# A change to a kernel

A Trainium2 kernel in Tile. Each change is traced through the code before it is run; then its result is given, and at the end why.

## The inputs

From the reference program:

~~~python
D_MODEL = 1024
BATCH = 1
SEQ = 1024
DEPTH = 1
DEC_BATCH = 8
DEC_SEQ = 8
PAST_LEN = 512
PAGE_SIZE = 128
N_BRANCH = 4
MIX_W = D_MODEL // 4
SB_HEADS = 4
SB_HD = MIX_W // SB_HEADS
SB_BLOCK = 128
SB_BIAS_INIT = -7.0
CONV_W = 3
RW_HD = 64
RW_HEADS = MIX_W // RW_HD
RW_DECAY_LORA = 32
RW_A_LORA = 32
RW_G_LORA = 64
RW_COLS = 3 * MIX_W + RW_DECAY_LORA + RW_A_LORA + RW_G_LORA
RW_GN_EPS = 64e-5
CHUNK = 128
SGU_GROUPS = 4
SGU_GD = MIX_W // SGU_GROUPS
N_MEM = 256
X_HEADS = 4
X_HD = D_MODEL // X_HEADS
D_FF = 4 * D_MODEL
ALPHA = (2 * DEPTH) ** 0.25
BETA = (8 * DEPTH) ** -0.25
LN_EPS = 1e-5
OFF_B = 3 * MIX_W
OFF_C = 6 * MIX_W
OFF_D = OFF_C + RW_COLS
IN_COLS = OFF_D + 2 * MIX_W
kernel_name = 'stickbreak_conv_rwkv7_sgu_hybrid_step'
~~~

The reference program's inputs, by name, type and shape:

~~~text
x_prompt: float32 [1, 1024, 1024]
x_sample: float32 [8, 8, 1024]
mem_prompt: float32 [1, 256, 1024]
cache_k: float32 [1, 40, 128, 4, 64]
cache_v: float32 [1, 40, 128, 4, 64]
page_table: int32 [8, 4]
cache_mem_k: float32 [1, 8, 256, 4, 256]
cache_mem_v: float32 [1, 8, 256, 4, 256]
state_conv: float32 [1, 8, 2, 256]
state_wkv: float32 [1, 8, 4, 64, 64]
state_shift: float32 [1, 8, 896]
w_in: float32 [1, 1024, 2944]
sb_bias: float32 [1, 4]
w_gate: float32 [1, 1024, 4096]
b_gate: float32 [1, 4096]
w_branch: float32 [1, 4, 256, 1024]
w_o: float32 [1, 1024, 1024]
conv_w: float32 [1, 3, 256]
rw_mu: float32 [1, 896]
rw_w0: float32 [1, 256]
rw_w2: float32 [1, 32, 256]
rw_a0: float32 [1, 256]
rw_a2: float32 [1, 32, 256]
rw_g2: float32 [1, 64, 256]
rw_kk: float32 [1, 256]
rw_ka: float32 [1, 256]
rw_rk: float32 [1, 4, 64]
rw_gn_g: float32 [1, 256]
rw_gn_b: float32 [1, 256]
sgu_ln_g: float32 [1, 256]
sgu_ln_b: float32 [1, 256]
sgu_ws: float32 [1, 4, 128, 128]
sgu_b: float32 [1, 4, 128]
w_mq: float32 [1, 1024, 1024]
w_mk: float32 [1, 1024, 1024]
w_mv: float32 [1, 1024, 1024]
w_mo: float32 [1, 1024, 1024]
w_up: float32 [1, 1024, 4096]
w_down: float32 [1, 4096, 1024]
ln1_g: float32 [1, 1024]
ln1_b: float32 [1, 1024]
ln2_g: float32 [1, 1024]
ln2_b: float32 [1, 1024]
ln3_g: float32 [1, 1024]
ln3_b: float32 [1, 1024]
~~~

## The kernel

This version passes the check below. Parts that the changes do not touch are left out, as marked.

~~~python
from contextlib import ExitStack
import numpy as np
import concourse.bass as bass
import concourse.tile as tile
from concourse import mybir
F32 = mybir.dt.float32
F32R = mybir.dt.float32r
I32 = mybir.dt.int32
AF = mybir.ActivationFunctionType
ALU = mybir.AluOpType
AX = mybir.AxisListType
PSUM = bass.MemoryType.PSUM
DRAM = bass.MemoryType.DRAM
T = 1088
NP = 1024
CH = ((0, 384), (384, 384), (768, 320))
DEC = float(np.exp(-0.5))
ALPHA = float(2.0 ** 0.25)
C_BG, C_CONV, C_MU, C_W0, C_A0, C_KK, C_KA, C_RK, C_GNG, C_GNB, C_SB = 0, 32, 38, 45, 47, 49, 51, 53, 55, 57, 59
NVEC = 63
CTEMPS = 7
ABUFS = 5
HR = (slice(0, 64), slice(64, 128))
def sv(a, x):
    return a.rearrange("p (s x) -> p s x", x=x)
class Kern:
    def __init__(self, ctx, tc, I, O, dbg=None):
        self.ctx, self.tc, self.nc, self.I, self.O, self.dbg = ctx, tc, tc.nc, I, O, dbg
        self.wk2 = False
    def pool(self, name, bufs=1, **kw):
        if kw.get("space") is not DRAM:
            kw["reuse_waits"] = "tile"
        return self.tc.tile_pool(name=name, bufs=bufs, **kw)
    def g(self, name, shape=None, pool=None, dtype=F32):
        return (pool or self.gp).tile(shape or [128, 1152], dtype, name=name, tag="g")
    def mm_ps(self, name="mm"):
        self.mmi += 1
        return self.mmp[self.mmi // 2 % len(self.mmp)].tile([128, 512], F32, name=name, tag="mm")
    def wk_ps(self, name="wk", tag="wk"):
        return self.psw.tile([128, 512], F32, name=name, tag=tag, bufs=2 if tag == "wk" and self.wk2 else None)
    def act_tables(self, *after):
        ld = self.nc.scalar.preload_act_table_set("natural_log_exp_and_others")
        for a in after:
            self.tc.add_manual_dep(ld.ins, a.ins.name, mybir.DependencyInfo(mybir.DependencyClass.NoSync, mybir.DependencyReason.DATA),
                                   reason="the functions before it are in another set")
    def split_w(self, src, eng=None, pool=None):
        nc = self.nc
        ph, pl = pool or (self.whi, self.wlo)
        raw = self.wraw.tile([128, 1024], F32, name="wraw", tag="raw")
        nc.sync.dma_start(raw, src)
        hi = ph.tile([128, 1024], F32R, name="whi", tag="hi")
        lo = pl.tile([128, 1024], F32R, name="wlo", tag="lo")
        nc.scalar.copy(hi, raw)
        (eng or self.lo_eng).tensor_sub(lo, raw, hi.bitcast(F32))
        return hi, lo
    def gemm_b(self, ps, n, w, x, kts=8, first=True, last=True):
        nc = self.nc
        steps = []
        for kt in range(kts):
            (wh, wl), (xh, xl) = w(kt), x(kt)
            steps += [(wh, xh), (wh, xl), (wl, xh)]
        for i, (a, b) in enumerate(steps):
            nc.tensor.matmul(ps[:, :n], a, b, start=first and i == 0, stop=last and i == len(steps) - 1)
    def gemm_a(self, ps, n, t, act, w, kts=8):
        nc = self.nc
        steps = []
        for kt in range(kts):
            ah, al = act(kt, t)
            wh, wl = w(kt)
            steps += [(ah, wh), (ah, wl)] if t == 8 else [(ah, wh), (al, wh), (ah, wl)]
        for i, (a, b) in enumerate(steps):
            nc.tensor.matmul(ps[:, :n], a, b, start=i == 0, stop=i == len(steps) - 1)
    @staticmethod
    def chunk_act(hi, lo):
        def f(kt, t):
            c, o = (2, 256) if t == 8 else (t // 3, (t % 3) * 128)
            return hi[c][:, kt, o:o + 128], (None if t == 8 else lo[c][:, kt, o:o + 128])
        return f
    def split_act(self, ps, hi, lo, c, kt, off, n):
        nc = self.nc
        nc.scalar.copy(hi[c][:, kt, off:off + n], ps)
        nc.vector.tensor_sub(lo[c][:, kt, off:off + n], ps, hi[c][:, kt, off:off + n].bitcast(F32))
        e = off + n
        if c == 2 and e == 320:
            nc.vector.tensor_copy(hi[2][:, kt, 320:384], lo[2][:, kt, 256:320].bitcast(F32))
    def run(self):
        tc, nc, I, O = self.tc, self.nc, self.I, self.O
        ctx = self.ctx
        const = ctx.enter_context(self.pool("const"))
        self.dr = ctx.enter_context(self.pool("scratch", space=DRAM))
        self.mmp, self.mmi = [ctx.enter_context(self.pool("psd", 2, space=PSUM))], 0
        self.wraw = ctx.enter_context(self.pool("wraw", 2))
        s_w = ExitStack()
        self.whi = s_w.enter_context(self.pool("whi", 2))
# ... lines 95 to 97 left out
        ident = self.ident = const.tile([128, 128], F32, name="ident")
        vec = self.vec = const.tile([128, NVEC], F32, name="vec")
        eps = self.eps = const.tile([128, 4], F32, name="eps")
        s_x = ExitStack()
        xp = s_x.enter_context(self.pool("xp", side="right"))
        self.xhi = [xp.tile([128, 8, 384], F32R, name=f"xhi{c}") for c in range(3)]
        self.xlo = [xp.tile([128, 8, 384 if c < 2 else 320], F32R, name=f"xlo{c}") for c in range(3)]
        self.xact = self.chunk_act(self.xhi, self.xlo)
        nc.sync.dma_start(vec, I["vec"])
        nc.sync.dma_start(ident, I["ident"])
        nc.vector.memset(eps[:, 0:1], 1e-5)
        nc.vector.memset(eps[:, 1:2], 64e-5)
        nc.vector.memset(eps[:, 2:3], 1.0)
        self.hC = self.dr.tile([128, 7, 1097], F32, name="hC")
        self.hD = self.dr.tile([128, 9, 512], F32, name="hD")
        self.qk = self.dr.tile([4, 128, T], F32, name="qk")
        self.vA = self.dr.tile([2, 128, 1152], F32, name="vA")
        self.br = [self.dr.tile([2, 128, T], F32, name=f"br{i}") for i in range(4)]
        self.mkv = self.dr.tile([2, 128, 2048], F32, name="mkv")
        self.bonus = self.dr.tile([128, 2, T], F32, name="bonus")
        self.x1d = self.dr.tile([9, 128, 1024], F32, name="x1d")
        s_db = ExitStack()
        self.db = s_db.enter_context(self.pool("db", 3))
        s_c = ExitStack()
        self.tp = s_c.enter_context(self.pool("ctemps", 1, side="right"))
        cc = s_c.enter_context(self.pool("cC", side="right"))
        self.psw = s_c.enter_context(self.pool("psc", 1, space=PSUM))
        self.psa = s_c.enter_context(self.pool("psa", 1, space=PSUM))
# ... lines 126 to 134 left out
        self.lo_eng = nc.vector
        s_a = ExitStack()
        dp = s_a.enter_context(self.pool("dD", side="right"))
        self.gp = s_a.enter_context(self.pool("gA", 6, side="right"))
        self.ab = s_a.enter_context(self.pool("aslots", ABUFS, side="right"))
        ca = s_a.enter_context(self.pool("cA", side="right"))
        self.psw = s_a.enter_context(self.pool("psA", 1, space=PSUM))
        self.branch_d(dp)
        self.branch_a(ca)
        with self.pool("memx") as mp:
            self.mem_kv(mp)
        s_a.close()
        s_m = ExitStack()
        self.mp = s_m.enter_context(self.pool("mixp", 16))
        s_pw = ExitStack()
        self.pw = s_pw.enter_context(self.pool("pw", 3))
        self.psw = s_m.enter_context(self.pool("psg", 3, space=PSUM))
        self.lo_eng = nc.vector
        mix = self.gates()
        s_x.close()
        s_pw.close()
        s_act = ExitStack()
        self.ap = s_act.enter_context(self.pool("act", 3, side="right"))
        act = self.split_mix(mix)
        s_m.close()
        s_w.close()
        self.mmp.append(ctx.enter_context(self.pool("psd2", 2, space=PSUM)))
        self.psw = ctx.enter_context(self.pool("psw2", 4, space=PSUM))
        self.rest(act)
        s_act.close()
    def load_x(self, c):
        nc, I = self.nc, self.I
        n = CH[c][1]
        for k in range(8):
            rv = self.ct("xraw").rearrange("p r n -> p (r n)")[:, :n]
            nc.sync.dma_start(rv, I[f"x{c}"][:, k, :])
            nc.scalar.copy(self.xhi[c][:, k, :n], rv)
            nc.vector.tensor_sub(self.xlo[c][:, k, :n], rv, self.xhi[c][:, k, :n].bitcast(F32))
        if c == 2:
            nc.vector.tensor_copy(self.xhi[2][:, :, 320:384], self.xlo[2][:, :, 256:320].bitcast(F32))
    def h_tile(self, src, chunks=(0, 1, 2), w=None):
        hi, lo = w or self.split_w(src)
        for c in chunks:
            c0, n = CH[c]
            ps = self.mm_ps()
            self.gemm_b(ps, n, lambda kt: (hi[:, kt * 128:kt * 128 + 128], lo[:, kt * 128:kt * 128 + 128]),
                        lambda kt: (self.xhi[c][:, kt, :n], self.xlo[c][:, kt, :n]))
            yield c, c0, n, ps
    def h_a(self):
        nc, I, O = self.nc, self.I, self.O
        for m in range(4):
            st = self.g("stA", pool=self.db)
            st8 = self.g("st8", pool=self.db) if m < 2 else None
            for c, c0, n, ps in self.h_tile(I["w_in"][7 + m]):
                nc.scalar.copy(st[:, c0:c0 + n], ps[:, :n])
            if m < 2:
                nc.gpsimd.dma_start(self.qk[m], st[:, :T])
# ... lines 192 to 211 left out
    def sb_chunk(self, ps, w, bias, carry, mask):
        nc = self.nc
        z, e = (self.ab.tile([128, 512], F32, name=x, tag=x) for x in ("z", "e"))
# ... lines 215 to 225 left out
        nc.vector.tensor_tensor_scan(rev, rev, rev, carry if carry is not None else 0.0, op0=ALU.add, op1=ALU.max)
# ... lines 227 to 229 left out
    def transpose_sb(self, blocks):
        nc = self.nc
        dst = self.ab.tile([128, 4, 128], F32, name="wT", tag="wT")
        nb, rows = len(blocks), blocks[0].shape[-1]
        ps = self.psw.tile([128, 512], F32, name="wtp", tag="wtp", bufs=2)
        for j, b in enumerate(blocks):
            nc.tensor.transpose(ps[:rows, j * 128:j * 128 + 128], b, self.ident)
        nc.vector.tensor_copy(dst[:rows, :nb, :], ps[:rows, :nb * 128].rearrange("p (j q) -> p j q", q=128))
        return dst
    def branch_a(self, ca):
        nc, I = self.nc, self.I
        am = ca.tile([128, 387], F32, name="am")
        nc.sync.dma_start(am, I["amask"])
        pt = ca.tile([128, 40], I32, name="pt")
        nc.sync.dma_start(pt, I["page_table"])
        ptf = ca.tile([128, 40], F32, name="ptf")
        nc.vector.tensor_copy(ptf, pt)
        nc.vector.tensor_scalar(ptf[:, 0:32], ptf[:, 0:32], 128.0, am[:, 384:385], op0=ALU.mult, op1=ALU.add)
        nc.vector.tensor_scalar(ptf[:, 32:40], ptf[:, 32:40], 32.0, am[:, 385:386], op0=ALU.mult, op1=ALU.add)
        rows = ca.tile([128, 40], I32, name="rows")
        nc.vector.tensor_copy(rows, ptf)
        pairs, own = [], []
        for pr in range(2):
            qT, kT, v = self.g("qT"), self.g("kT"), self.g("v", [128, 9, 128])
            nc.sync.dma_start(qT[:, :T], self.qk[pr])
            nc.sync.dma_start(kT[:, :T], self.qk[2 + pr])
            nc.sync.dma_start(v.rearrange("p a b -> p (a b)"), self.vA[pr])
            nc.scalar.mul(qT[:, :T], qT[:, :T], 0.125)
            pairs.append((qT, kT, v))
            qb = ca.tile([128, 8, 2, 8], F32, name=f"qb{pr}")
            nc.gpsimd.memset(qb, 0.0)
            for hh in range(2):
                nc.vector.tensor_copy(qb[HR[hh], :, hh, :], sv(qT[HR[hh], NP:T], 8))
            kv = ca.tile([128, 192], F32, name=f"kv{pr}")
            nc.vector.tensor_copy(kv[:, 0:64], kT[:, NP:T])
            nc.vector.tensor_copy(kv[0:64, 64:192], v[0:64, 8, :])
            own.append((qb.rearrange("p s h q -> p (s h q)"), kv))
        zs = self.sample_scores(own, rows)
        for pr in range(2):
            if pr == 1:
                self.sample_a(own, zs, am, rows, ca)
            qT, kT, v = pairs[pr]
            for i4 in range(2):
                yo = self.ab.tile([128, 4, 128], F32, name="yo", tag="yo", bufs=1)
                for i in range(4 * i4, 4 * i4 + 4):
                    n = (i + 1) * 128
                    yps = self.wk_ps("yps", "y")
                    carry = [None, None]
                    for o in range(i // 4 * 512, -1, -512):
                        w = min(512, n - o)
                        zps = [self.psw.tile([128, 512], F32, name="z", tag="z", bufs=2) for _ in range(2)]
                        for hh in range(2):
                            nc.tensor.matmul(zps[hh][:, :w], qT[HR[hh], i * 128:i * 128 + 128], kT[HR[hh], o:o + w], start=True, stop=True)
                        for hh in range(2):
                            wt, S = self.sb_chunk(zps[hh][:, :w], w, self.vec[:, C_SB + 2 * pr + hh:C_SB + 2 * pr + hh + 1], carry[hh],
                                                  (i * 128 - o, 128, am[:, 0:128], am[:, 128:256]) if carry[hh] is None else None)
                            first, carry[hh] = carry[hh] is None, S[:, 0:1]
                            wT = self.transpose_sb([wt[:, j * 128:j * 128 + 128] for j in range(w // 128)])
                            for j in range(w // 128):
                                nc.tensor.matmul(yps[:, HR[hh]], wT[:, j, :], v[:, o // 128 + j, HR[hh]], start=first and hh == 0 and j == 0,
                                                 stop=o == 0 and hh == 1 and j == w // 128 - 1)
                    nc.vector.tensor_copy(yo[:, i % 4, :], yps[:, 0:128])
                yT = self.transpose_sb([yo[:, j, :] for j in range(4)])
                nc.gpsimd.dma_start(self.br[0][pr, :, i4 * 512:i4 * 512 + 512], yT.rearrange("p j q -> p (j q)"))
    def gather(self, t, src, rows, j):
        self.nc.gpsimd.indirect_dma_start(t, None, src, bass.IndirectOffsetOnAxis(ap=rows[:, j:j + 1], axis=0))
    def sample_scores(self, own, rows):
        nc, I = self.nc, self.I
        zs = [self.ab.tile([128, 4, 128], F32, name="zs", tag="zs", bufs=2) for _ in range(2)]
        for s4 in range(2):
            zT = self.psw.tile([128, 2, 4, 64], F32, name="zT", tag="d", bufs=1)
            for s in range(4):
                for j in range(4):
                    kp = self.ab.tile([128, 256], F32, name="kp", tag="kp", bufs=4)
# ... lines 304 to 310 left out
    def sample_a(self, own, zss, am, rows, ca):
        nc, I = self.nc, self.I
        wTs, yps = [], []
        for pr in range(2):
            qb, kv = own[pr]
            zs = zss[pr]
            zp = self.psw.tile([128, 512], F32, name="zp", tag="wtp", bufs=2)
# ... lines 318 to 321 left out
            bias = ca.tile([128, 1], F32, name=f"sbb{pr}")
# ... lines 323 to 329 left out
            if pr == 0:
                ysp = self.psw.tile([128, 512], F32, name="ysp", tag="d", bufs=1)
# ... lines 332 to 334 left out
        for s in range(8):
            vp = self.ab.tile([128, 4, 256], F32, name="vp", tag="vp", bufs=1)
# ... lines 337 to 341 left out
        for pr in range(2):
            yo = self.ab.tile([128, 64], F32, name="yos", tag="yos", bufs=2)
# ... lines 344 to 346 left out
    def branch_b(self):
        nc, I, O, db = self.nc, self.I, self.O, self.db
        for pr in range(2):
# ... lines 350 to 353 left out
            stc = self.sm.tile([128, 16], F32, name="stc", tag="stc")
# ... lines 355 to 365 left out
            cv = self.sm.tile([128, 9, 2], F32, name="cv", tag="cv")
# ... lines 367 to 381 left out
    def h_d(self):
        nc, I = self.nc, self.I
        for half in range(2):
            w = [self.split_w(I["w_d"][half * 2 + j]) for j in range(2)]
            wd = lambda kt: tuple(a[:, (kt % 4) * 256:(kt % 4) * 256 + 256] for a in w[kt // 4])
            for t0 in (0, 4, 8):
# ... lines 388 to 398 left out
                P = 128 if t0 < 8 else 64
                nc.gpsimd.dma_start(self.hD[:P, t0:t0 + nt, half * 256:half * 256 + 256], st[:P, :nt])
    def branch_d(self, dp):
        nc, I, O = self.nc, self.I, self.O
        gb = dp.tile([128, 2, 256], F32, name="sgln")
        nc.sync.dma_start(gb.rearrange("p a b -> p (a b)"), I["sgu_ln"])
        sb = dp.tile([128, 8], F32, name="sgub")
        nc.sync.dma_start(sb, I["sgu_b"])
        ws = dp.tile([128, 4, 128], F32, name="ws")
        nc.sync.dma_start(ws.rearrange("p a b -> p (a b)"), I["sgu_ws"])
        w8 = dp.tile([64, 4, 64], F32, name="ws8")
        nc.sync.dma_start(w8.rearrange("p a b -> p (a b)"), I["sgu_ws8"])
        tm = dp.tile([128, 192], F32, name="tmask")
        nc.sync.dma_start(tm, I["tmask"])
        nc.vector.tensor_mul(ws, ws, tm[:, None, 0:128].to_broadcast([128, 4, 128]))
        nc.vector.tensor_mul(w8, w8, tm[0:64, None, 128:192].to_broadcast([64, 4, 64]))
        for t0, nt in ((0, 4), (4, 4), (8, 1)):
            P, w, b0 = (128, ws, 0) if t0 < 8 else (64, w8, 4)
            u, v = (dp.tile([128, 4, 256], F32, name=x, tag=x) for x in ("du", "dv"))
            last = []
            for hf, d in enumerate((u, v)):
                nc.sync.dma_start(d[:P, :nt], self.hD[:P, t0:t0 + nt, hf * 256:hf * 256 + 256])
                last.append(nc.scalar.activation(d[:P, :nt], d[:P, :nt], AF.Gelu_apprx_tanh))
            self.act_tables(*last)
            for t in range(nt):
                self.layer_norm(v[:P, t, :], P, 256, gb[:P, 0, :], gb[:P, 1, :])
            if t0 == 8:
                nc.gpsimd.dma_start(O["chunk_v"], v[0:64, 0, :])
            for g in range(4):
                e = slice(64 * g, 64 * g + 64)
                ps = self.psw.tile([128, 512], F32, name="dg", tag="d", bufs=1)
                pv = ps[:P, 0:64 * nt].rearrange("p (c e) -> p c e", e=64)
                nc.tensor.matmul(pv, w[:, g, :], v[:P, :nt, e], start=True, stop=True)
                nc.vector.scalar_tensor_tensor(u[:P, :nt, e], pv, sb[:P, b0 + g:b0 + g + 1], u[:P, :nt, e], op0=ALU.add, op1=ALU.mult)
            for pr in range(2):
                ps = self.psw.tile([128, 512], F32, name="dtr", tag="d", bufs=1)
                for j in range(nt):
                    nc.tensor.transpose(ps[:, j * 128:j * 128 + P], u[:P, j, 128 * pr:128 * pr + 128], self.ident[:P, :P])
                n = 512 if nt == 4 else 64
                yT = dp.tile([128, 512], F32, name="yTD", tag="yTD", bufs=2)
                nc.scalar.copy(yT[:, :n], ps[:, :n])
                nc.gpsimd.dma_start(self.br[3][pr, :, t0 * 128:t0 * 128 + n], yT[:, :n])
    def layer_norm(self, d, P, n, g, b):
        nc = self.nc
        ng = (n + 511) // 512
        st = self.sm.tile([128, 2, 6], F32, name="bn", tag="bn")
        for i in range(ng):
            nc.vector.bn_stats(st[:P, i, :], d[:, i * 512:min(n, i * 512 + 512)])
        mv = self.sm.tile([128, 2], F32, name="mv", tag="bnmv")
        nc.vector.bn_aggr(mv[:P], st[:P, :ng, :])
        rs = self.sm.tile([128, 3], F32, name="rs", tag="bnrs")
# ... lines 450 to 455 left out
    def ct(self, name, tag="t"):
        return self.tp.tile([128, 2, 264], F32, name=name, tag=tag, bufs=CTEMPS if tag == "t" else 4)
    def cf(self, name, n, tag="t"):
        return self.ct(name, tag).rearrange("p r n -> p (r n)")[:, :2 * n].rearrange("p (r n) -> p r n", n=n)
    def h_c(self, cc):
        nc, I, O = self.nc, self.I, self.O
        sh0 = cc.tile([128, 56], F32, name="sh0")
        shn = cc.tile([128, 7, 9], F32, name="shn")
        nc.sync.dma_start(sh0, I["shift0"])
        st, w = {}, {}
        def head(m):
            st[m] = t = self.g("stC", pool=self.db)
            nc.vector.memset(t[:, 0:1], 0.0)
            nc.vector.tensor_copy(sv(t[:, 1025:1097], 9)[:, :, 0:1], sh0[:, 8 * m:8 * m + 8].rearrange("p (s x) -> p s x", x=1))
        def part(m, chunks):
            smp = sv(st[m][:, 1025:1097], 9)
            for c, c0, n, ps in self.h_tile(None, chunks, w[m]):
                k = min(n, NP - c0)
                nc.scalar.copy(st[m][:, 1 + c0:1 + c0 + k], ps[:, :k])
                if k < n:
                    nc.scalar.copy(smp[:, :, 1:9], sv(ps[:, k:n], 8))
        def tail(m):
            nc.vector.tensor_copy(shn[:, m, 0:1], st[m][:, 1024:1025])
            nc.vector.tensor_copy(shn[:, m, 1:9].rearrange("p (s x) -> p s x", x=1), sv(st[m][:, 1025:1097], 9)[:, :, 8:9])
            nc.gpsimd.dma_start(self.hC[:, m], st[m][:, :1097])
        order = (6, 2, 3, 0, 1, 4, 5)
# ... lines 482 to 496 left out
    def branch_c(self, cc):
        nc, I, O = self.nc, self.I, self.O
        vec = self.vec
        self.cc = cc
        cm = self.cm = cc.tile([128, 648], F32, name="cmask")
        self.lw = cc.tile([128, 256], F32, name="lw")
        self.smask = cc.tile([128, 320], F32, name="smask")
        self.omu = cc.tile([128, 7], F32, name="omu")
# ... lines 505 to 508 left out
        S = cc.tile([128, 2, 64], F32, name="S", tag="S", bufs=2)
        nc.vector.memset(S, 0.0)
        order = (0, 4, 1, 2, 3)
        TT = self.TT = cc.tile([128, 8, 128], F32, name="TT")
# ... lines 513 to 516 left out
        nxt = self.c_pre(order[1])
        for i, c in enumerate(order):
# ... lines 519 to 523 left out
            if c < 4:
                S = self.c_chain(d, S)
# ... lines 526 to 531 left out
    def c_pre(self, c):
        nc, vec, cc = self.nc, self.vec, self.cc
# ... lines 534 to 536 left out
        V = lambda q, pr: vec[:, q + pr:q + pr + 1]
        flat = lambda a: a.rearrange("p r n -> p (r n)")
        by = lambda a: a.rearrange("p r (s x) -> p (r s) x", x=x)
        d = {"c": c, "n": n, "x": x, "ns": ns}
        def shifted(m, k, name, tag="t"):
            raw, xs = self.ct("raw"), self.cf(name, n, tag)
            nc.sync.dma_start(raw[:, :k, :w], self.hC[:, m:m + k, o:o + w])
            for i in range(k):
                mu, om = vec[:, C_MU + m + i:C_MU + m + i + 1], self.omu[:, m + i:m + i + 1]
                if smp:
                    cur, prev, out = sv(raw[:, i, 0:72], 9)[:, :, 1:9], sv(raw[:, i, 0:72], 9)[:, :, 0:8], sv(xs[:, i], 8)
                else:
                    cur, prev, out = raw[:, i, 1:n + 1], raw[:, i, 0:n], xs[:, i]
                nc.scalar.mul(out, prev, mu)
                nc.vector.scalar_tensor_tensor(out, cur, om, out, op0=ALU.mult, op1=ALU.add)
            return xs
        def headsum(a):
            ps = self.wk_ps("hs")
            nc.tensor.matmul(ps[:, :2 * n].rearrange("p (r n) -> p r n", n=n), self.bones, a, start=True, stop=True)
            return ps[:, :2 * n].rearrange("p (r n) -> p r n", n=n)
        xl = shifted(6, 1, "xl")[:, 0]
        tl = d["tl"] = cc.tile([128, 256], F32, name="tl", tag="tl", bufs=3)
# ... lines 559 to 561 left out
        sg, a = self.cf("sg", n), self.cf("aa", n)
        for rows, dst, b in ((slice(0, 32), sg, C_W0), (slice(32, 64), a, C_A0)):
            ps = self.wk_ps("lo")
# ... lines 565 to 573 left out
        pc = d["pc"] = cc.tile([128, 2, 8], F32, name="pc", tag="pc", bufs=2)
# ... lines 575 to 595 left out
        ps = headsum(rn)
        nc.vector.tensor_scalar(rn, ps, 1e-24, None, op0=ALU.max)
        self.rsqrt(rn, self.cf("rs", n), kk, nc.gpsimd)
        at, bh, kh, v = (self.cf(q, n, "v") for q in ("at", "bh", "kh", "v"))
        rt = flat(cc.tile([128, 2, 256], F32, name="rt", tag="rt", bufs=2))[:, :2 * n].rearrange("p (r n) -> p r n", n=n)
# ... lines 601 to 611 left out
        raw = self.ct("raw")
# ... lines 613 to 621 left out
        ps = headsum(r)
        nc.vector.tensor_mul(r, ps, v)
        c0 = NP if smp else 256 * c
        nc.gpsimd.dma_start(self.bonus[:, :, c0:c0 + n], r)
        d.update(at=at, bh=bh, kh=kh, v=v, rt=rt)
        return d
    def rsqrt(self, s, r, out, eng=None):
        nc = self.nc
        eng = eng or nc.vector
        nc.scalar.activation(r, s, AF.Ln)
        nc.scalar.activation(r, r, AF.Exp, scale=-0.5)
        nc.vector.tensor_mul(s, s, r)
        eng.tensor_mul(out, out, r)
        nc.vector.tensor_mul(s, s, r)
        nc.vector.tensor_scalar(s, s, -0.5, 1.5, op0=ALU.mult, op1=ALU.add)
        nc.vector.tensor_mul(out, out, s)
    def c_blocks(self, d):
# ... lines 639 to 641 left out
        at, bh, kh, rt, v = (d[q] for q in ("at", "bh", "kh", "rt", "v"))
        tok = d["tok"] = cc.tile([128, 4, 4, 128], F32, name="tok", tag="tok", bufs=2)
        Mrb = d["Mrb"] = cc.tile([128, 4, 2, 128], F32, name="Mrb", tag="Mrb", bufs=2)
        U = d["U"] = cc.tile([128, 2, 2, 2, 64], F32, name="U", tag="U", bufs=2)
        Y = d["Y"] = cc.tile([128, 2, 256], F32, name="Y", tag="Y", bufs=2)
        L = d["L"] = cc.tile([128, 4, 2, 128], F32, name="L", tag="L", bufs=2)
# ... lines 648 to 651 left out
        for pr in range(2):
            for b in range(nblk):
# ... lines 654 to 658 left out
                g = self.psw.tile([128, 2, 4, 128], F32, name="gr", tag="gr")
# ... lines 660 to 663 left out
                lm = cc.tile([128, 2, 2, 128], F32, name="lm", tag="lm", bufs=2)
# ... lines 665 to 675 left out
    def c_solve(self, d):
        nc, cc, c = self.nc, self.cc, d["c"]
        L = d["L"]
        Ld = self.dr.tile([4, 8, 32, 32], F32, name="Ld", tag=f"Ld{c}")
        Li = cc.tile([128, 32, 32], F32, name="Li", tag="Li")
        Ti = cc.tile([128, 8, 32], F32, name="Ti", tag="Ti")
        tp = cc.tile([128, 8, 32], F32, name="tpr", tag="tpr")
# ... lines 683 to 697 left out
        Td = self.dr.tile([4, 8, 8, 4, 32], F32, name="Td", tag=f"Td{c}")
        for e in range(4):
            nc.sync.dma_start(Td[:, :, :, e, :].rearrange("q i l t -> (q i) l t"), Ti[32 * e:32 * e + 32])
        TT = self.TT
        for q in range(4):
            nc.sync.dma_start(TT[32 * q:32 * q + 32, :, 32 * q:32 * q + 32], Td[q].rearrange("i l e t -> (l e) i t"))
    def c_uw(self, d):
# ... lines 705 to 707 left out
        TT, U, L = self.TT, d["U"], d["L"]
        WT = d["WT"] = cc.tile([128, 2, 256], F32, name="WT", tag="WT")
        work = [(pr, b, 2 * pr + b, d["tok"][:nb, 2 * pr + b, 0]) for pr in range(2) for b in range(nblk)]
        if not smp:
            for pr, b, pb, atok in work:
# ... lines 713 to 716 left out
                e1 = cc.tile([128, 2, 128], F32, name="e1", tag="e1")
# ... lines 718 to 734 left out
    def c_chain(self, d, S):
# ... lines 736 to 740 left out
        S2 = cc.tile([128, 2, 64], F32, name="S", tag="S", bufs=2)
        nc.vector.tensor_mul(S2, S, pc[:, :, 4:5].to_broadcast([128, 2, 64]))
        S = S2
        for kx in range(4):
            b, q, ts = kx // 2, HR[kx % 2], slice(64 * kx, 64 * kx + 64)
            SA = cc.tile([128, 2, 2, 64], F32, name="SA", tag="SA", bufs=2)
            st = self.psa.tile([128, 2, 512], F32, name="st", tag="st")
# ... lines 748 to 751 left out
            tmp = cc.tile([128, 2, 64], F32, name="tmpS", tag="tmpS", bufs=2)
# ... lines 753 to 759 left out
            S2 = cc.tile([128, 2, 64], F32, name="S", tag="S", bufs=2)
# ... lines 761 to 765 left out
            S = S2
        return S
    def c_sample(self, d):
        nc, I, O, cm, cc = self.nc, self.I, self.O, self.cm, self.cc
        tok, Mrb, U, WT, rt, Y, pc = (d[q] for q in ("tok", "Mrb", "U", "WT", "rt", "Y", "pc"))
        for pr in range(2):
# ... lines 772 to 778 left out
            st = self.psa.tile([128, 2, 512], F32, name="sas", tag="st")
            snp = self.psw.tile([128, 2, 4, 128], F32, name="snp", tag="gr")[:, 0].rearrange("p a b -> p (a b)")
            SA = cc.tile([128, 128], F32, name="SAs", tag="SA", bufs=2)
            for hh in range(2):
                R = HR[hh]
# ... lines 784 to 798 left out
    def c_norm(self, d):
        nc, vec, cc, n = self.nc, self.vec, self.cc, d["n"]
        V = lambda q, pr: vec[:, q + pr:q + pr + 1]
        c0 = NP if d["c"] == 4 else 256 * d["c"]
        Y = d["Y"][:, :, :n]
        q, q2 = (cc.tile([128, 2, 2, 128], F32, name=x, tag="lm", bufs=2).rearrange("p a b c -> p (a b c)")[:, :2 * n]
                 .rearrange("p (r n) -> p r n", n=n) for x in ("gnq", "gnr"))
        bo = cc.tile([128, 2, 256], F32, name="bor", tag="bor")[:, :, :n]
        nc.sync.dma_start(bo, self.bonus[:, :, c0:c0 + n])
        ps = self.wk_ps("gn")
# ... lines 809 to 812 left out
        ps = self.wk_ps("gn")
# ... lines 814 to 820 left out
        ps = self.wk_ps("gt")
# ... lines 822 to 825 left out
    def mem_kv(self, mp):
        nc, I, O = self.nc, self.I, self.O
        mh, ml = [], []
        for j in range(2):
            raw = self.wraw.tile([128, 1024], F32, name="mraw", tag="raw")
            nc.sync.dma_start(raw, I["memT"][j])
            h = mp.tile([128, 4, 256], F32R, name=f"memh{j}")
            l = mp.tile([128, 4, 256], F32R, name=f"meml{j}")
            rv = raw.rearrange("p (k n) -> p k n", n=256)
            nc.scalar.copy(h, rv)
            nc.vector.tensor_sub(l, rv, h.bitcast(F32))
            mh.append(h)
            ml.append(l)
        x = lambda kt: (mh[kt // 4][:, kt % 4, :], ml[kt // 4][:, kt % 4, :])
        for m in range(8):
            hi, lo = self.split_w(I["w_mk"][m])
            ps = self.mm_ps()
            self.gemm_b(ps, 256, lambda kt: (hi[:, kt * 128:kt * 128 + 128], lo[:, kt * 128:kt * 128 + 128]), x)
            st = mp.tile([128, 256], F32, name="mst", tag="mst", bufs=2)
            nc.scalar.copy(st, ps[:, :256])
            for o in (self.mkv[0][:, m * 256:m * 256 + 256], O["mkT"][:, m, :]):
                nc.sync.dma_start(o, st)
        for qd in range(4):
            w = [self.split_w(I["w_mv"][qd, j]) for j in range(2)]
            for t in range(2):
                ps = self.mm_ps()
                tk = slice(t * 128, t * 128 + 128)
                steps = []
                for kt in range(8):
                    wh, wl = (a[:, (kt % 4) * 256:(kt % 4) * 256 + 256] for a in w[kt // 4])
                    xh, xl = x(kt)
                    steps += [(xh[:, tk], wh), (xl[:, tk], wh), (xh[:, tk], wl)]
                for i, (p, q) in enumerate(steps):
                    nc.tensor.matmul(ps[:, :256], p, q, start=i == 0, stop=i == len(steps) - 1)
                st = mp.tile([128, 256], F32, name="mst", tag="mst", bufs=2)
                nc.scalar.copy(st, ps[:, :256])
                for o in (self.mkv[1][:, t * 1024 + qd * 256:t * 1024 + qd * 256 + 256], O["mv"][:, t, qd * 256:qd * 256 + 256]):
                    nc.sync.dma_start(o, st)
    def gates(self):
        nc, I, mp = self.nc, self.I, self.mp
        mix = [self.g("mix", pool=mp) for _ in range(8)]
        order = (3, 1, 2, 0)
        def load(i):
            bh = [self.g("bhi", pool=mp, dtype=F32R) for _ in range(2)]
            bl = [self.g("blo", pool=mp, dtype=F32R) for _ in range(2)]
            for c, (c0, n) in enumerate(CH):
                raw = self.wraw.tile([128, 1024], F32, name="braw", tag="raw")
                rv = raw[:, :2 * n].rearrange("p (k n) -> p k n", n=n)
                nc.sync.dma_start(rv, self.br[i][:, :, c0:c0 + n].rearrange("k p n -> p k n"))
                for k in range(2):
                    nc.scalar.copy(bh[k][:, c0:c0 + n], rv[:, k, :])
                    nc.vector.tensor_sub(bl[k][:, c0:c0 + n], rv[:, k, :], bh[k][:, c0:c0 + n].bitcast(F32))
            return bh, bl, [self.split_p(I["w_br"][i, k]) for k in range(2)]
        nxt = load(order[0])
        for gi, i in enumerate(order):
            bh, bl, pw = nxt
            for m in range(8):
                ms = slice(m * 128, m * 128 + 128)
                hi, lo = self.split_w(I["w_gate"][8 * i + m])
                if m == 4 and gi < 3:
                    nxt = load(order[gi + 1])
                for c, (c0, n) in enumerate(CH):
                    cs = slice(c0, c0 + n)
                    ps = self.mm_ps()
                    self.gemm_b(ps, n, lambda kt: (hi[:, kt * 128:kt * 128 + 128], lo[:, kt * 128:kt * 128 + 128]),
                                lambda kt: (self.xhi[c][:, kt, :n], self.xlo[c][:, kt, :n]))
                    pp = self.wk_ps("pp")
                    self.gemm_b(pp, n, lambda kt: (pw[kt][0][:, ms], pw[kt][1][:, ms]),
                                lambda kt: (bh[kt][:, cs], bl[kt][:, cs]), kts=2)
                    sg = mp.tile([128, 384], F32, name="sg", tag="sg", bufs=3)
                    nc.scalar.activation(sg[:, :n], ps[:, :n], AF.Sigmoid, bias=self.vec[:, 8 * i + m:8 * i + m + 1])
                    if gi == 0:
                        nc.vector.tensor_mul(mix[m][:, cs], sg[:, :n], pp[:, :n])
                    else:
                        nc.vector.tensor_mul(sg[:, :n], sg[:, :n], pp[:, :n])
                        nc.gpsimd.tensor_add(mix[m][:, cs], mix[m][:, cs], sg[:, :n])
        return mix
    def split_p(self, src):
        return self.split_w(src, pool=(self.pw, self.pw))
    def new_act(self):
        hi = [self.ap.tile([128, 8, 384], F32R, name=f"ah{c}", tag="ah") for c in range(3)]
        lo = [self.ap.tile([128, 8, 384], F32R, name=f"al{c}", tag="al") for c in range(3)]
        return hi, lo
    def split_mix(self, mix):
        nc = self.nc
        hi, lo = self.new_act()
        for c, (c0, n) in enumerate(CH):
            for m in range(8):
                src = mix[m][:, c0:c0 + n]
                nc.scalar.copy(hi[c][:, m, :n], src)
                nc.vector.tensor_sub(lo[c][:, m, :n], src, hi[c][:, m, :n].bitcast(F32))
                if c == 2:
                    nc.vector.tensor_copy(hi[2][:, m, 320:384], lo[2][:, m, 256:320].bitcast(F32))
        return hi, lo
    def out_proj(self, act, wsrc, xsrc, lnw, spill=None):
        nc = self.nc
# ... lines 922 to 925 left out
        for half in range(2):
            w = [self.split_w(wsrc[half, j]) for j in range(4)]
            ws = lambda kt: tuple(a[:, (kt % 2) * 512:(kt % 2) * 512 + 512] for a in w[kt // 2])
            hs = slice(half * 512, half * 512 + 512)
            for t in range(9):
                P = 128 if t < 8 else 64
                if half == 0:
                    yt = self.g("yacc", [128, 1024])
                    nc.sync.dma_start(yt[:P], xsrc(t))
                    y.append(yt)
                ps = self.mm_ps()
                self.gemm_a(ps, 512, t, self.chunk_act(*act), ws)
                nc.vector.scalar_tensor_tensor(y[t][:P, hs], y[t][:P, hs], ALPHA, ps[:P], op0=ALU.mult, op1=ALU.add)
                if t == 8:
                    ex = self.sm.tile([64, 512], F32, name="ex8", tag="ex8", bufs=1)
                    nc.scalar.copy(ex, ps[64:128])
                    nc.vector.tensor_add(y[t][:P, hs], y[t][:P, hs], ex)
                if half == 1:
# ... lines 944 to 952 left out
    def norm_rows(self, d, P, g, b):
        nc = self.nc
        st = self.sm.tile([128, 2, 6], F32, name="bn", tag="bn")
        for i in range(2):
            nc.vector.bn_stats(st[:P, i, :], d[:, i * 512:i * 512 + 512])
        mv = self.sm.tile([128, 2], F32, name="mv", tag="bnmv")
        nc.vector.bn_aggr(mv[:P], st[:P])
        rs = self.sm.tile([128, 2], F32, name="rs", tag="bnrs")
# ... lines 961 to 968 left out
    def to_act(self, act, y, t):
        nc = self.nc
        hi, lo = act
        P = 128 if t < 8 else 64
# ... lines 973 to 984 left out
    def softmax(self, ps, name="pT"):
        nc, sm = self.nc, self.pm
        v = ps.rearrange("p (h k) -> p h k", k=256)
        mx = sm.tile([128, 2], F32, name="mx", tag="mx", bufs=2)
        nc.vector.tensor_reduce(mx, v, axis=AX.X, op=ALU.max)
        nc.vector.tensor_scalar(mx, mx, -0.0625, None, op0=ALU.mult)
        p = sm.tile([128, 2, 256], F32, name="p", tag="p", bufs=2)
        su = sm.tile([128, 2], F32, name="su", tag="su", bufs=2)
# ... lines 993 to 1001 left out
        pT = sm.tile([128, 4, 128], F32, name=name, tag=name, bufs=2 if name == "pT" else 1)
        nc.scalar.copy(pT.rearrange("p a b -> p (a b)"), tp)
        return pT
    def rest(self, act):
        nc, I, O, ctx = self.nc, self.I, self.O, self.ctx
# ... lines 1007 to 1013 left out
        mk, mv = pm.tile([128, 8, 256], F32, name="mk"), pm.tile([128, 2, 1024], F32, name="mv")
# ... lines 1015 to 1018 left out
        at = self.new_act()
        sT = self.wk_ps("ssT")
        def sample_keys(hp):
            for s in range(8):
                ck = self.g("ck", [128, 4, 256])
                nc.sync.dma_start(ck.rearrange("p a b -> p (a b)"), I["cmk"][s, hp])
                for h in range(2):
                    for kb in range(2):
                        col = kb * 256 + (2 * hp + h) * 64 + 8 * s
                        for ct in range(2):
                            nc.tensor.matmul(sT[:, col:col + 8], ck[:, 2 * h + ct, kb * 128:kb * 128 + 128],
                                             q[4 * hp + 2 * h + ct][:, NP + 8 * s:NP + 8 * s + 8], start=ct == 0, stop=ct == 1)
        def sample_weights():
            st = self.pm.tile([128, 512], F32, name="sT", tag="p", bufs=2)
            nc.vector.tensor_copy(st, sT)
            sp = self.mm_ps("ssp")
            for kb in range(2):
                for hp in range(2):
                    nc.tensor.transpose(sp[:, hp * 256 + kb * 128:hp * 256 + kb * 128 + 128],
                                        st[:, kb * 256 + hp * 128:kb * 256 + hp * 128 + 128], self.ident)
            return self.softmax(sp, "pTs")
        def sample_values(ov, pT, s):
            cv = [self.g("cvs", [128, 1024]) for _ in range(2)]
            for kb in range(2):
                nc.sync.dma_start(cv[kb], I["cmv"][s, kb])
            for m in range(8):
                h = m // 2
                for kb in range(2):
                    nc.tensor.matmul(ov[:, m * 64 + 8 * s:m * 64 + 8 * s + 8], cv[kb][:, m * 128:m * 128 + 128],
                                     pT[:, (h // 2) * 2 + kb, (h % 2) * 64 + 8 * s:(h % 2) * 64 + 8 * s + 8], start=kb == 0, stop=kb == 1)
# ... lines 1049 to 1058 left out
        def split(ps, n, c, o, ks):
            nc.scalar.copy(at[0][c][:, ks, o:o + n], ps)
            nc.vector.tensor_sub(at[1][c][:, ks, o:o + n], ps, at[0][c][:, ks, o:o + n].bitcast(F32))
# ... lines 1062 to 1087 left out
        for t in range(9):
            P = 128 if t < 8 else 64
            nc.gpsimd.tensor_scalar(y[t][:P], y[t][:P], ALPHA, None, op0=ALU.mult)
        rp = ctx.enter_context(self.pool("rp", 2))
        def up(m, pool):
            h_, l_ = self.g("fh", pool=fp, dtype=F32R), self.g("fl", pool=pool, dtype=F32R)
            hi, lo = self.split_w(I["w_up"][m])
            for c, (c0, n) in enumerate(CH):
# ... lines 1096 to 1098 left out
                r = rp.tile([128, 384], F32, name="r", tag="r")
# ... lines 1100 to 1105 left out
        def down(ms, hl, last=None):
            w = [self.split_w(I["w_down"][m]) for m in ms]
            act = lambda kt, t: tuple(a[:, t * 128:t * 128 + 128] for a in hl[kt])
            for t in (range(9) if not last else (8, *range(8))):
                P = 128 if t < 8 else 64
                for half in range(2):
# ... lines 1112 to 1115 left out
                    if t == 8:
                        ex = self.sm.tile([64, 512], F32, name="ex8", tag="ex8", bufs=1)
# ... lines 1118 to 1126 left out
        gb = [self.ap.tile([128, 1024], F32, name=x, tag="ah" if i else "al") for i, x in enumerate(("lng", "lnb"))]
# ... lines 1128 to 1130 left out
def _ktiles(w, m):
    M = w.shape[1]
    return w.reshape(8, 128, M // m, m).transpose(2, 1, 0, 3)
def _consts():
# ... lines 1135 to 1161 left out
    return {"cmask": cm, "amask": am, "tmask": tm, "smask": np.tile(sm, (128, 1)), "teye": te.reshape(128, 8, 32), "ident": np.eye(128, dtype=f)}
def _prep(a):
    x = np.concatenate([a["x_prompt"][0], a["x_sample"].reshape(64, 1024)])
    xT = x.T.reshape(8, 128, T).transpose(1, 0, 2)
    d = dict(_consts())
    for c, (c0, n) in enumerate(CH):
        d[f"x{c}"] = xT[:, :, c0:c0 + n]
    d["xtok"] = x
# ... lines 1170 to 1175 left out
    d["w_d"] = quarter(w[:, 2432:2944]).reshape(4, 128, 1024)
    d["w_gate"] = _ktiles(a["w_gate"][0], 128).reshape(32, 128, 1024)
    d["w_br"] = a["w_branch"][0].reshape(4, 2, 128, 1024)
    d["w_o"], d["w_mo"] = half(a["w_o"][0]), half(a["w_mo"][0])
# ... lines 1180 to 1188 left out
    d["page_table"] = np.concatenate([np.tile(pt.reshape(1, 32), (128, 1)), np.repeat(pt.T, 32, 0)], 1)
# ... lines 1190 to 1193 left out
    rep = lambda v: np.tile(v.reshape(1, -1), (128, 1))
    d["vec"] = np.concatenate([cols(a["b_gate"][0]), cols(a["conv_w"][0]), cols(a["rw_mu"][0]), cols(a["rw_w0"][0]),
                               cols(a["rw_a0"][0]), cols(a["rw_kk"][0]), cols(a["rw_ka"][0]), cols(a["rw_rk"][0]),
                               cols(a["rw_gn_g"][0]), cols(a["rw_gn_b"][0]), rep(a["sb_bias"][0])], 1)
# ... lines 1198 to 1200 left out
    d["sgu_ws"] = ws.transpose(2, 0, 1).reshape(128, 512)
    w8 = np.zeros((8, 8, 4, 8, 8), ws.dtype)
    for n in range(8):
        w8[n, :, :, n, :] = ws[:, :8, :8].transpose(2, 0, 1)
    d["sgu_ws8"] = w8.reshape(64, 256)
    b = a["sgu_b"][0].T
    sb = np.zeros((128, 8), b.dtype)
    sb[:, 0:4] = b
    sb[:64, 4:8] = np.tile(b[:8], (8, 1))
# ... lines 1210 to 1215 left out
_OUTS = {"y": (T, 1024), "kT": (2, 128, T), "v": (2, 128, 1152), "mkT": (128, 8, 256), "mv": (128, 2, 1024), "conv": (2, 128, 18),
# ... lines 1217 to 1224 left out
    pw = o["p_wkv"].reshape(2, 64, 2, 64).transpose(2, 0, 3, 1).reshape(1, 1, 4, 64, 64)
# ... lines 1226 to 1235 left out
def _build(tc, ins, outs):
    with ExitStack() as ctx:
        Kern(ctx, tc, ins, outs).run()
def kernel(**inputs):
    import concourse.bacc as bacc
    from concourse.bass_utils import run_bass_kernel_spmd
    arrays = _prep({k: np.asarray(v) for k, v in inputs.items()})
    nc = bacc.Bacc("TRN2", target_bir_lowering=False, num_devices=1)
    ins = {k: nc.dram_tensor(f"in_{k}", v.shape, mybir.dt.from_np(v.dtype), kind="ExternalInput").ap() for k, v in arrays.items()}
    outs = {k: nc.dram_tensor(f"out_{k}", s, F32, kind="ExternalOutput").ap() for k, s in _OUTS.items()}
    with tile.TileContext(nc) as tc:
        _build(tc, ins, outs)
    r = run_bass_kernel_spmd(nc, [{f"in_{k}": v for k, v in arrays.items()}], core_ids=[0])
    return _post({k: r.results[0][f"out_{k}"] for k in _OUTS})
~~~

## The check

Each version is built for the chip and then run in the instruction-level simulator with its race detector on. The run must end, and the outputs must be finite and agree with the reference within bounds. A version can fail by a data race, a semaphore race, a deadlock, NaN or inf, wrong values, a read of memory that it has not written, or a refusal by the build. The simulator fills memory that was never written with NaN and refuses most reads of bytes that still belong to an earlier tile. Tile gives a tile its slot at its first write; tiles of one tag take their slots in the order in which the code first writes them, while other ready work may be reordered; a deadlock over slots is found when the kernel is built.

## Change 1, to the kernel above

~~~diff
--- before.py
+++ after.py
@@ -20,6 +20,7 @@
 NVEC = 63
 CTEMPS = 7
 ABUFS = 5
+EARLY, LATE = (3,), (1, 2, 0)
 HR = (slice(0, 64), slice(64, 128))
 def sv(a, x):
     return a.rearrange("p (s x) -> p s x", x=x)
@@ -113,6 +114,7 @@
         self.qk = self.dr.tile([4, 128, T], F32, name="qk")
         self.vA = self.dr.tile([2, 128, 1152], F32, name="vA")
         self.br = [self.dr.tile([2, 128, T], F32, name=f"br{i}") for i in range(4)]
+        self.early = {i: self.dr.tile([8, 128, T], F32, name=f"gate{i}") for i in EARLY}
         self.mkv = self.dr.tile([2, 128, 2048], F32, name="mkv")
         self.bonus = self.dr.tile([128, 2, T], F32, name="bonus")
         self.x1d = self.dr.tile([9, 128, 1024], F32, name="x1d")
@@ -134,20 +136,23 @@
         s_db.close()
         self.lo_eng = nc.vector
         s_a = ExitStack()
-        dp = s_a.enter_context(self.pool("dD", side="right"))
         self.gp = s_a.enter_context(self.pool("gA", 6, side="right"))
         self.ab = s_a.enter_context(self.pool("aslots", ABUFS, side="right"))
         ca = s_a.enter_context(self.pool("cA", side="right"))
         self.psw = s_a.enter_context(self.pool("psA", 1, space=PSUM))
-        self.branch_d(dp)
-        self.branch_a(ca)
-        with self.pool("memx") as mp:
+        with self.pool("dD") as dp, self.pool("memx") as mp:
+            self.branch_d(dp)
+            self.branch_a(ca)
             self.mem_kv(mp)
+        with self.pool("early") as ep:
+            self.pw = ep
+            for i in EARLY:
+                self.gate_early(ep, i)
         s_a.close()
         s_m = ExitStack()
         self.mp = s_m.enter_context(self.pool("mixp", 16))
         s_pw = ExitStack()
-        self.pw = s_pw.enter_context(self.pool("pw", 3))
+        self.pw = s_pw.enter_context(self.pool("pw"))
         self.psw = s_m.enter_context(self.pool("psg", 3, space=PSUM))
         self.lo_eng = nc.vector
         mix = self.gates()
@@ -861,47 +866,60 @@
                 nc.scalar.copy(st, ps[:, :256])
                 for o in (self.mkv[1][:, t * 1024 + qd * 256:t * 1024 + qd * 256 + 256], O["mv"][:, t, qd * 256:qd * 256 + 256]):
                     nc.sync.dma_start(o, st)
+    def load_br(self, pool, i):
+        nc = self.nc
+        bh = [self.g("bhi", pool=pool, dtype=F32R) for _ in range(2)]
+        bl = [self.g("blo", pool=pool, dtype=F32R) for _ in range(2)]
+        for c, (c0, n) in enumerate(CH):
+            raw = self.wraw.tile([128, 1024], F32, name="braw", tag="raw")
+            rv = raw[:, :2 * n].rearrange("p (k n) -> p k n", n=n)
+            nc.sync.dma_start(rv, self.br[i][:, :, c0:c0 + n].rearrange("k p n -> p k n"))
+            for k in range(2):
+                nc.scalar.copy(bh[k][:, c0:c0 + n], rv[:, k, :])
+                nc.vector.tensor_sub(bl[k][:, c0:c0 + n], rv[:, k, :], bh[k][:, c0:c0 + n].bitcast(F32))
+        return bh, bl
+    def gate_tile(self, i, m, br, pp_ps, sgp):
+        nc, I = self.nc, self.I
+        bh, bl = br
+        hi, lo = self.split_w(I["w_gate"][8 * i + m])
+        raw = self.pw.tile([128, 256], F32, name="pwr", tag="pwr", bufs=2)
+        nc.sync.dma_start(raw, I["w_br"][i, m])
+        ph = self.pw.tile([128, 256], F32R, name="pwh", tag="pwh", bufs=2)
+        pl = self.pw.tile([128, 256], F32R, name="pwl", tag="pwl", bufs=2)
+        nc.scalar.copy(ph, raw)
+        nc.vector.tensor_sub(pl, raw, ph.bitcast(F32))
+        for c, (c0, n) in enumerate(CH):
+            cs = slice(c0, c0 + n)
+            ps = self.mm_ps()
+            self.gemm_b(ps, n, lambda kt: (hi[:, kt * 128:kt * 128 + 128], lo[:, kt * 128:kt * 128 + 128]),
+                        lambda kt: (self.xhi[c][:, kt, :n], self.xlo[c][:, kt, :n]))
+            pp = pp_ps()
+            self.gemm_b(pp, n, lambda kt: (ph[:, kt * 128:kt * 128 + 128], pl[:, kt * 128:kt * 128 + 128]),
+                        lambda kt: (bh[kt][:, cs], bl[kt][:, cs]), kts=2)
+            sg = sgp.tile([128, 384], F32, name="sg", tag="sg", bufs=3)
+            nc.scalar.activation(sg[:, :n], ps[:, :n], AF.Sigmoid, bias=self.vec[:, 8 * i + m:8 * i + m + 1])
+            nc.vector.tensor_mul(sg[:, :n], sg[:, :n], pp[:, :n])
+            yield cs, sg[:, :n]
+    def gate_early(self, pool, i):
+        br = self.load_br(pool, i)
+        for m in range(8):
+            for cs, p in self.gate_tile(i, m, br, lambda: self.mm_ps("pp"), pool):
+                self.nc.sync.dma_start(self.early[i][m, :, cs], p)
     def gates(self):
         nc, I, mp = self.nc, self.I, self.mp
-        mix = [self.g("mix", pool=mp) for _ in range(8)]
-        order = (3, 1, 2, 0)
-        def load(i):
-            bh = [self.g("bhi", pool=mp, dtype=F32R) for _ in range(2)]
-            bl = [self.g("blo", pool=mp, dtype=F32R) for _ in range(2)]
-            for c, (c0, n) in enumerate(CH):
-                raw = self.wraw.tile([128, 1024], F32, name="braw", tag="raw")
-                rv = raw[:, :2 * n].rearrange("p (k n) -> p k n", n=n)
-                nc.sync.dma_start(rv, self.br[i][:, :, c0:c0 + n].rearrange("k p n -> p k n"))
-                for k in range(2):
-                    nc.scalar.copy(bh[k][:, c0:c0 + n], rv[:, k, :])
-                    nc.vector.tensor_sub(bl[k][:, c0:c0 + n], rv[:, k, :], bh[k][:, c0:c0 + n].bitcast(F32))
-            return bh, bl, [self.split_p(I["w_br"][i, k]) for k in range(2)]
-        nxt = load(order[0])
-        for gi, i in enumerate(order):
-            bh, bl, pw = nxt
+        mix = []
+        for m in range(8):
+            mix.append(self.g("mix", pool=mp))
+            nc.sync.dma_start(mix[m][:, :T], self.early[EARLY[0]][m])
+        nxt = self.load_br(mp, LATE[0])
+        for gi, i in enumerate(LATE):
+            br = nxt
             for m in range(8):
-                ms = slice(m * 128, m * 128 + 128)
-                hi, lo = self.split_w(I["w_gate"][8 * i + m])
-                if m == 4 and gi < 3:
-                    nxt = load(order[gi + 1])
-                for c, (c0, n) in enumerate(CH):
-                    cs = slice(c0, c0 + n)
-                    ps = self.mm_ps()
-                    self.gemm_b(ps, n, lambda kt: (hi[:, kt * 128:kt * 128 + 128], lo[:, kt * 128:kt * 128 + 128]),
-                                lambda kt: (self.xhi[c][:, kt, :n], self.xlo[c][:, kt, :n]))
-                    pp = self.wk_ps("pp")
-                    self.gemm_b(pp, n, lambda kt: (pw[kt][0][:, ms], pw[kt][1][:, ms]),
-                                lambda kt: (bh[kt][:, cs], bl[kt][:, cs]), kts=2)
-                    sg = mp.tile([128, 384], F32, name="sg", tag="sg", bufs=3)
-                    nc.scalar.activation(sg[:, :n], ps[:, :n], AF.Sigmoid, bias=self.vec[:, 8 * i + m:8 * i + m + 1])
-                    if gi == 0:
-                        nc.vector.tensor_mul(mix[m][:, cs], sg[:, :n], pp[:, :n])
-                    else:
-                        nc.vector.tensor_mul(sg[:, :n], sg[:, :n], pp[:, :n])
-                        nc.gpsimd.tensor_add(mix[m][:, cs], mix[m][:, cs], sg[:, :n])
+                if m == 4 and i != LATE[-1]:
+                    nxt = self.load_br(mp, LATE[gi + 1])
+                for cs, p in self.gate_tile(i, m, br, lambda: self.wk_ps("pp"), mp):
+                    nc.gpsimd.tensor_add(mix[m][:, cs], mix[m][:, cs], p)
         return mix
-    def split_p(self, src):
-        return self.split_w(src, pool=(self.pw, self.pw))
     def new_act(self):
         hi = [self.ap.tile([128, 8, 384], F32R, name=f"ah{c}", tag="ah") for c in range(3)]
         lo = [self.ap.tile([128, 8, 384], F32R, name=f"al{c}", tag="al") for c in range(3)]
@@ -1175,7 +1193,7 @@
     d["w_v"] = quarter(w[:, 512:768])[0]
     d["w_d"] = quarter(w[:, 2432:2944]).reshape(4, 128, 1024)
     d["w_gate"] = _ktiles(a["w_gate"][0], 128).reshape(32, 128, 1024)
-    d["w_br"] = a["w_branch"][0].reshape(4, 2, 128, 1024)
+    d["w_br"] = a["w_branch"][0].reshape(4, 2, 128, 8, 128).transpose(0, 3, 2, 1, 4).reshape(4, 8, 128, 256)
     d["w_o"], d["w_mo"] = half(a["w_o"][0]), half(a["w_mo"][0])
     d["w_mq"], d["w_mk"] = (_ktiles(a[k][0], 128).reshape(8, 128, 1024) for k in ("w_mq", "w_mk"))
     d["w_mv"] = quarter(a["w_mv"][0])
~~~

### Trace

1. The diff, hunk by hunk.
- Constants `EARLY = (3,)`, `LATE = (1, 2, 0)`.
- New DRAM tile `self.early[3]`, shape [8, 128, 1088].
- `run`: `dD` loses `side="right"` and opens with `memx` around `branch_d`, `branch_a`, `mem_kv`. A new pool `early` (default `bufs=1`) is opened, becomes `self.pw`, and is passed to `gate_early`. Pool `pw` goes from 3 slots to the default 1.
- New `load_br(pool, i)`: four tiles through `self.g(..., pool=pool)`, tag "g", plus `braw` of tag "raw".
- New `gate_tile`: tags `pwr`, `pwh`, `pwl` ([128, 256], `bufs=2`), `sg` (`bufs=3`), PSUM tags "mm" and "wk".
- New `gate_early`: `pp` comes from `mm_ps`, and `sg` is stored to `early[3]`.
- `gates`: `mix[m]` is loaded from `early[3][m]`, and the three late branches are added. `split_p` is removed.
- `_prep`: `w_br` becomes [4, 8, 128, 256].

2. Does the new `w_br` layout match its reader? The reshape gives axes (i, k, p, m, c). `transpose(0, 3, 2, 1, 4)` gives (i, m, p, k, c), flattened to [i, m, p, k*128+c]. `ph[:, kt*128:kt*128+128]` with kt = 0, 1 is row block kt and column block m. That is the old `pw[kt][0][:, ms]`. The `raw` tile [128, 256] matches `I["w_br"][i, m]`. The arithmetic is unchanged.

3. How many slots does tag "g" have in pool `early`? `def pool(self, name, bufs=1, **kw)` and `with self.pool("early") as ep` give one. `g` calls `(pool or self.gp).tile(shape or [128, 1152], dtype, name=name, tag="g")` with no `bufs`, so the names `bhi` and `blo` do not separate the tiles. `gate_early` calls `self.load_br(pool, i)` with `ep`. The tiles `bh[0]`, `bh[1]`, `bl[0]`, `bl[1]` therefore share one slot of 1152 × 4 = 4608 bytes a partition. In the passing code the same four came from `mixp` with 16 slots: 8 `mix`, 4 current and 4 prefetched.

4. `load_br(ep, 3)` by hand, chunk c = 0, c0 = 0, n = 384.
- `braw` number 0 is filled from `self.br[3][:, :, 0:384]`.
- k = 0: `nc.scalar.copy(bh[k][:, c0:c0 + n], rv[:, k, :])` is the first write of `bh[0]`, which takes the only slot.
- Next: `nc.vector.tensor_sub(bl[k][:, c0:c0 + n], rv[:, k, :], bh[k][:, c0:c0 + n].bitcast(F32))` is the first write of `bl[0]`. It needs a "g" slot, and the same instruction reads `bh[0]`.
A slot is released after all accesses to its tile, and this `tensor_sub` is one of the accesses to `bh[0]`. The instruction can start only when `bh[0]` is released, and `bh[0]` is released only after the instruction has run. The cycle is one instruction long.

5. Can another schedule avoid it? Tiles of one tag are first written in the order the code writes them: `bh[0]`, `bl[0]`, `bh[1]`, `bl[1]`. Even in another order, `bl[0]` is computed from `bh[0]`, so both must be resident together. The later readers need more. For m = 0, c = 0, `gemm_b(pp, n, ..., kts=2)` builds the steps (ph0, bh0), (ph0, bl0), (pl0, bh0), (ph1, bh1), (ph1, bl1), (pl1, bh1). All four tiles are read again for every m up to 7, chunk 2 (columns 768 to 1088). Four slots are needed and one exists. The `bufs=2` and `bufs=3` arguments in `gate_tile` apply to the tags `pwr`, `pwh`, `pwl` and `sg`, not to "g". `reuse_waits="tile"` is set for every pool that is not DRAM, and nothing in the printed lines makes it add slots. This is a deadlock over slots, and such a deadlock is found when the kernel is built.

6. Do `ps` and `pp` fit together in `gate_early`? Both come from `mm_ps`. `self.mmp` holds one pool, `psd`, with 2 slots, so the index `mmi // 2 % 1` is always 0. Trip m = 0, c = 0: `ps` takes one bank and `pp` the other. The Sigmoid reads `ps`, and `tensor_mul` reads `pp` as its single PSUM input. Trip c = 1: the new `ps` needs the old `ps` released, which happens after the Sigmoid, and the Sigmoid depends on nothing later. Two live tiles in two slots form no cycle. Each group opens with `start=first and i == 0` in its own bank. No PSUM pool is added.

7. Tag "raw" has 2 slots in `wraw`. Each `braw` is read by four instructions in its own chunk. Each `wraw` is read by the copy and the subtraction in `split_w`. With enough "g" slots these release in turn. In the late loop the prefetch at m == 4 comes before `gate_tile(i, 4, ...)` runs its `split_w`, which changes the order of writes but holds no raw tile for longer.

8. Who writes `early[3]` before it is read? `gate_early` stores `self.early[i][m, :, cs]` for m = 0..7 and cs = 0:384, 384:768, 768:1088, which covers all T = 1088 columns. `gates` reads `early[3][m]` into `mix[m][:, :T]`. The Trainium skill, page "DMA: Bandwidth & Descriptors", states that two DMAs on one queue are not ordered and that the reader must wait for the writer's completion. `early[3]` is a tile of the DRAM pool `self.dr`, so Tile tracks the stores and places that wait. Columns 1088 to 1152 of `mix` stay unwritten, and `split_mix` reads only `c0:c0 + n`, ending at 1088. `br[3]` is written by `branch_d` at columns 0:512, 512:1024 and 1024:1088 for both `pr`, ahead of `load_br`.

9. The late loop. gi = 0, i = 1: at m = 4, branch 2 is loaded. gi = 1, i = 2: at m = 4, branch 0 is loaded. gi = 2, i = 0 equals `LATE[-1]`, so no load follows and `LATE[3]` is never indexed. Tag "g" in `mixp` peaks at 8 + 4 + 4 = 16, equal to its slots. The third set of four replaces branch 1's tiles, whose last readers ran at gi = 0, m = 7. `nc.gpsimd.tensor_add` takes `mix` and `sg`, both in SBUF, so GpSimd touches no PSUM. `ph` (float32r) is written by ScalarE and `pl` by VectorE, from a float32 `raw` loaded without a cast on the Sync queue, which is legal for each engine.

10. Space. `dD` moves sides and now lives beside `memx`, which adds up to 20 KiB a partition (four 4 KiB halves and two 1 KiB `mst` slots) for the span of `branch_d` and `branch_a`. Pool `early` holds 4608 + 6 × 1024 + 3 × 1536 = 15360 bytes, after those two pools close. Pool `pw` shrinks to 6 KiB. The sizes of `whi`, `wlo` and `sm` are in lines left out of `run`, so the total cannot be formed.

11. Weighing. The slot cycle of steps 3 to 5 is certain on every schedule: one "g" slot in `early`, and a `tensor_sub` that writes `bl[0]` while reading `bh[0]`. It is met at build time, before any simulation. A lack of SBUF space from the longer life of `memx` is possible but not shown by the printed lines, so it ranks second. The layout, the DRAM round trip and the late loop close cleanly. The forecast is a deadlock found by the build at the first write of `bl[0]` in `gate_early`.

Verdict before the run: it deadlocks (chance of passing: 2 in 100).

### Result

The version deadlocked.

~~~text
DeadlockException: Deadlock detected!
Tile pwh_7628 (needed by I-7630, InstTensorCopy from kernel.py::889) is waiting for a slot of tag 'pwh' (without tag= or offset=, a tile's tag is its name) of pool 'early' (bufs=2); all of that tag's slots are held by pwh_7388, pwh_7508.
Tile pwr_7866 (needed by I-7867, InstDMACopy from kernel.py::886) is waiting for a slot of tag 'pwr' (without tag= or offset=, a tile's tag is its name) of pool 'early' (bufs=2); all of that tag's slots are held by pwr_7626, pwr_7746.
Tile braw_7374 (needed by I-7375, InstDMACopy from kernel.py::876) is waiting for a slot of tag 'raw' of pool 'wraw' (bufs=2); all of that tag's slots are held by braw_7362, braw_7368.
Tile blo_7360 (needed by I-7365, InstTensorTensor from kernel.py::879) is waiting for a slot of tag 'g' of pool 'early' (bufs=1); all of that tag's slots are held by bhi_7358.
Tile pwr_8900 (needed by I-8901, InstDMACopy from kernel.py::886) is waiting for a slot of tag 'pwr' (without tag= or offset=, a tile's tag is its name) of pool 'pw' (bufs=2); all of that tag's slots are held by pwr_8638, pwr_8758.
Tile pwh_8640 (needed by I-8642, InstTensorCopy from kernel.py::889) is waiting for a slot of tag 'pwh' (without tag= or offset=, a tile's tag is its name) of pool 'pw' (bufs=2); all of that tag's slots are held by pwh_8400, pwh_8520.
If the tiles on a line above must be live at the same time, raise bufs= for their tag or give some of them another tag.
  line 1264, in kernel: with tile.TileContext(nc) as tc:
~~~

## Trying a fix

Steps 3 to 5 found this fault: `blo_7360` (`bl[0]`) waits in `tensor_sub` I-7365 for the one "g" slot of pool `early`, held by `bhi_7358` (`bh[0]`). The other waits follow. Four tiles must live together, so `early` needs four slots.

~~~diff
--- before.py
+++ after.py
@@ -145,5 +145,5 @@
             self.branch_a(ca)
             self.mem_kv(mp)
-        with self.pool("early") as ep:
+        with self.pool("early", 4) as ep:
             self.pw = ep
             for i in EARLY:
~~~

Four slots hold `bh` and `bl` for all of `gate_early`; the smaller tags keep their own counts. The pool grows to 18432 + 6144 + 4608 = 29184 bytes a partition. It opens after `dD` and `memx` close, which together held about 35 KiB while the same right-side pools were open, so space should suffice. Pool `pw` needs no change, as its three tags carry `bufs=2`. A hidden second fault in the late loop remains a small risk. Chance of passing: 89 in 100.

The patched version passed the check.

The run confirms that four "g" slots let the build finish and the outputs pass; the patched version was not run on a chip. It does not show that four is the least number. The patch cures the fault for the check. Nothing of the change is given up, and `early` grows by 3 × 4608 = 13824 bytes a partition. Separate tags for the four tiles in `load_br` would free `early` of the cycle too, but `load_br` also draws from `mixp`, whose default of 16 slots would then hold for each tag, so those tags would need `bufs` of their own.

## Why change 1 failed

Tiles of one tag share that tag's slots, and a slot is freed only after the last access to its tile. An instruction that reads one such tile and first writes another therefore needs two slots. The single slot comes from the default in `def pool(self, name, bufs=1, **kw)`, since `g` passes no `bufs` of its own. Before the change the same lines drew from `mixp` with 16 slots.

On a chip. The build stops while the instructions are being ordered, so no program exists and nothing reaches a chip.

The trace in hindsight. Steps 3 and 4 decided it, and both hold. Step 5's need of four slots matches the repair; no run with two or three is shown. Step 10 miscounted `memx`: four 4 KiB halves and two 1 KiB `mst` slots make 18 KiB a partition, not 20. It also listed `whi` among the sizes left out, though `self.pool("whi", 2)` and its [128, 1024] tile in `split_w` are printed. Neither slip touches the verdict. Step 5 took it that `reuse_waits="tile"` adds no slots, and the message's "bufs=1" confirms it. Step 10's doubt about space rested on left-out lines. The patched version keeps `dD` beside `memx` and gives `early` 29184 bytes, and it passed, so that doubt is settled. It also keeps the layout, the two "mm" slots and the late loop of steps 2, 6 and 9.

To carry over. When a helper that allocates under a fixed tag is handed a newly opened pool, count the tiles of that tag that are live together and compare the count with the pool's `bufs`, the default included. An instruction that reads one tile of a tag and first writes another needs two slots by itself.
